# A change to a kernel

A Trainium2 kernel in raw Bass. Each change is traced through the code before it is run; then its result is given, and at the end why.

## The inputs

From the reference program:

~~~python
D_MODEL = 1024
BATCH = 1
SEQ = 1024
DEPTH = 1
A_HEADS = 4
A_QK_DIM = 64
A_WIDTH = A_HEADS * 2 * A_QK_DIM
Q_BLOCK = 128
N_BUCKETS = 32
MAX_DISTANCE = 128
B_HEADS = 4
B_HEAD_DIM = 64
B_WIDTH = B_HEADS * B_HEAD_DIM
B_DECAY_LORA = 64
B_AAA_LORA = 64
B_GATE_LORA = 128
B_LNX_EPS = 64e-5
C_GROUPS = 4
C_GROUP_DIM = 64
C_WIDTH = C_GROUPS * C_GROUP_DIM
CHUNK = 128
A_COLS = 3 * A_WIDTH
B_COLS = 3 * B_WIDTH + B_DECAY_LORA + B_AAA_LORA + B_GATE_LORA
C_COLS = 2 * C_WIDTH
IN_COLS = A_COLS + B_COLS + C_COLS
MIX_WIDTH = A_WIDTH + B_WIDTH + C_WIDTH
N_EXPERTS = 64
TOP_K = 8
N_GROUPS = 8
TOPK_GROUPS = 4
EXPERTS_PER_GROUP = N_EXPERTS // N_GROUPS
D_EXPERT = 256
D_SHARED = 256
ROUTED_SCALE = 2.5
EXPERT_BLOCK = 256
RMS_EPS = 1e-6
kernel_name = 'hybrid_diffattn_rwkv7_gmlp_moe_block'
~~~

The reference program's inputs, by name, type and shape:

~~~text
x: float32 [1, 1024, 1024]
c: float32 [1, 1024]
w_ada: float32 [1, 1024, 6144]
b_ada: float32 [1, 6144]
norm_pre_mix: float32 [1, 1024]
norm_post_mix: float32 [1, 1024]
norm_pre_ffn: float32 [1, 1024]
norm_post_ffn: float32 [1, 1024]
w_in: float32 [1, 1024, 3072]
w_out: float32 [1, 1024, 1024]
rel_bias_table: float32 [32, 4]
diff_lambda: float32 [1, 4, 64]
diff_subln: float32 [1, 128]
rwkv_mu: float32 [1, 1024]
rwkv_w0: float32 [1, 256]
rwkv_w2: float32 [1, 64, 256]
rwkv_a0: float32 [1, 256]
rwkv_a2: float32 [1, 64, 256]
rwkv_g2: float32 [1, 128, 256]
rwkv_k_k: float32 [1, 256]
rwkv_k_a: float32 [1, 256]
rwkv_r_k: float32 [1, 4, 64]
rwkv_lnx_g: float32 [1, 256]
rwkv_lnx_b: float32 [1, 256]
gmlp_ln_g: float32 [1, 256]
gmlp_ln_b: float32 [1, 256]
gmlp_w_s: float32 [1, 4, 128, 128]
gmlp_b_s: float32 [1, 4, 128]
router_w: float32 [1, 1024, 64]
router_bias: float32 [1, 64]
exp_w1: float32 [1, 64, 1024, 256]
exp_w3: float32 [1, 64, 1024, 256]
exp_w2: float32 [1, 64, 256, 1024]
shared_w1: float32 [1, 1024, 256]
shared_w3: float32 [1, 1024, 256]
shared_w2: float32 [1, 256, 1024]
~~~

## The kernel

This version passes the check below. Parts that the changes do not touch are left out, as marked.

~~~python
import concourse.bass as bass
from concourse import mybir
from contextlib import ExitStack
import math
import numpy as np
F32 = mybir.dt.float32
F32R = mybir.dt.float32r
ALU = mybir.AluOpType
ACT = mybir.ActivationFunctionType
AX = mybir.AxisListType
P = 128
D = 1024
S = 1024
NT = S // P
KC = D // P
# ... lines 16 to 18 left out
BH, BD = 4, 64
BW = BH * BD
# ... lines 21 to 33 left out
        self.eng, self.sem, self.n = eng, sem, 0
    def then(self, ins):
        self.n += 1
        ins.then_inc(self.sem, 1)
        self.eng.wait_ge(self.sem, self.n)
# ... lines 39 to 42 left out
def project(nc, io, dr, keep):
# ... lines 44 to 47 left out
    HALF = 2 * D
    GELU_AT = lambda t: 5 + 4 * t
    ADA_AT = [u for u in range(5, 6 * UNITS) if u % 5 in (0, 2, 4)][:2 * KC]
    with ExitStack() as ctx:
        sb = lambda n, s, dt=F32: ctx.enter_context(nc.sbuf_tensor(n, s, dt))
        spent = keep["spent"]
        def sem(n):
            spent.append(ctx.enter_context(nc.semaphore(n)))
            return spent[-1]
# ... lines 57 to 68 left out
        e_col, cond, one = sb("e_col", [P, KC]), sb("cond", [P, KC]), sb("one_col", [P, 1])
        scale, shift = sb("scale_col", [P, KC]), sb("shift_col", [P, KC])
        mod, modT = sb("mod_col", [P, 4 * KC]), sb("mod_rows", [4 * KC, P])
        xs, st = sb("x_stats", [P, 3, NT]), sb("z_stats", [P, 5])
        bank = [ctx.enter_context(nc.psum_tensor(f"pbank{n}", [P, BANK], F32)) for n in range(8)]
# ... lines 74 to 96 left out
        x_rstd, xn_ready, x_mm, hT_high, hT_low = sem("x_rstd"), sem("xn_ready"), sem("x_mm"), sem("hT_high_done"), sem("hT_low_done")
        high_done, low_done = sem("w_high_done"), sem("w_low_done")
# ... lines 99 to 111 left out
        def _(sp):
# ... lines 113 to 136 left out
            def store_yc(t):
                sp.wait_ge(yc_ready, t + 1)
                sp.dma_start(dr["ymix"][t * P:(t + 1) * P, AW + BW:D], yc[:]).then_inc(yc_out, 16)
# ... lines 140 to 152 left out
            sp.dma_start(dr["rows"][0, HALF:].rearrange("(n p) -> n p", p=P), modT[:]).then_inc(rows_out, 16)
# ... lines 154 to 157 left out
            for h in range(AH):
                src = bass.AP(by_dist.tensor, h * P * 3 * P + P - 1, [[3 * P - 1, P], [1, 2 * P]])
                sp.dma_start(keep["bias"][:, h, :], src).then_inc(bias_in, 16)
# ... lines 161 to 166 left out
        def _(pool):
            pool.wait_ge(x_mm, KC)
            for n in range(2 * KC):
# ... lines 170 to 172 left out
                pool.dma_start(ada_slot[n % 2], io["w_ada"][0][r * P:(r + 1) * P, HALF * (1 + n // KC):HALF * (2 + n // KC)]).then_inc(slot_in[n % 2], 16)
        @block.scalar
        def _(act):
# ... lines 176 to 178 left out
            act.activation(e_col[:], e_col[:], ACT.Exp, scale=-1.0).then_inc(c_exp, 1)
            def split(g, i):
                act.wait_ge(w_in[g % 2][i], g // 2 * 16 + 16)
                act.copy(w_high[g % 2][:, pieces[i], :], w_raw[g % 2][:, pieces[i], :]).then_inc(high_done, 1)
            for b in range(2):
# ... lines 184 to 188 left out
                act.activation(xs[:, 2, s], xs[:, 1, s], ACT.Exp, scale=-0.5).then_inc(x_rstd, 1)
                for k in range(KC):
# ... lines 191 to 193 left out
                    at, col, add = h_bank(b, k), scale[:, k:k + 1], shift[:, k:k + 1]
                    act.activation(hT[0][:, k, b * BANK:(b + 1) * BANK], at[:], ACT.Identity, scale=col, bias=add).then_inc(hT_high, 1)
                    if k % 2:
# ... lines 197 to 205 stand in the diff
                src = bank[u % RING]
                if g == Z:
# ... lines 208 to 224 left out
            for u in range(6 * UNITS):
# ... lines 226 to 232 left out
                if 0 <= t < NT and at == 0:
                    act.wait_ge(arg_ready, t + 1)
                    act.activation(zt[:], zt[:], ACT.Exp, scale=-1.0).then_inc(e_ready, 1)
                if 0 <= t < NT and at == 1:
# ... lines 237 to 239 left out
                    act.activation(st[:, 4:5], st[:, 3:4], ACT.Exp, scale=-0.5).then_inc(v_rstd, 1)
        @block.vector
        def _(dve):
            step = Steps(dve, dve_step)
            tt, ts, stt = dve.tensor_tensor, dve.tensor_scalar, dve.scalar_tensor_tensor
            dve.memset(one[:], 1.0).then_inc(ones_ready, 1)
# ... lines 246 to 253 left out
            def ada_add(part, k, src):
                a = acc[part % 2][:]
                if k == 0:
                    q = ts(a, src, cond[:, 0:1], None, ALU.mult)
                else:
# ... lines 259 to 267 stand in the diff
            stt(scale[:], scale[:], 1.0, cols[:, 48:56], ALU.add, ALU.mult).then_inc(mod_ready, 1)
            dve.wait_ge(mod_ready, 1)
            def low(g, i):
# ... lines 271 to 279 stand in the diff
                    if k % 2:
                        dve.wait_ge(full_ready, b * (KC // 2) + k // 2 + 1)
                        whole = full[k // 2]
                    else:
                        step.then(ts(zt[:], h_bank(b, k)[:], scale[:, k:k + 1], shift[:, k:k + 1], ALU.mult, ALU.add))
# ... lines 285 to 293 stand in the diff
                dve.wait_ge(proj_read, t + 1)
                step.then(tt(zt[:], z[:, t, :], z[:, t, :], ALU.mult))
                step.then(ts(zt[:], zt[:], GELU_3, GELU_1, ALU.mult, ALU.add))
                step.then(tt(zt[:], zt[:], z[:, t, :], ALU.mult))
                ts(zt[:], zt[:], -80.0, None, ALU.max).then_inc(arg_ready, 1)
            def gelu(t):
# ... lines 300 to 306 left out
                ts(v, v, st[:, 1:2], None, ALU.add).then_inc(var_in, 1)
# ... lines 308 to 344 left out
            dve.tensor_copy(table_b[:], table[:].unsqueeze(2).to_broadcast([N_BUCKETS + 1, AH, P])).then_inc(table_done, 1)
            def bias_of(h):
                dve.wait_ge(bias_mm, h + 1)
                step.then(dve.tensor_copy(st[:, 0:1], ps_s[:, 0:1]))
                ts(bias_rows[:, h, :], ps_s[:, 0:3 * P], st[:, 0:1], None, ALU.subtract).then_inc(bias_rows_ready, 1)
# ... lines 350 to 362 left out
        def _(pe):
# ... lines 364 to 373 left out
            def transpose_x(b, k):
                pe.wait_ge(xn_ready, 4 * b + 4)
                if b == 0 and k == KC - 1:
                    pe.wait_ge(mod_ready, 1)
                if b:
                    pe.wait_ge(hT_low, KC if k < 4 else KC + k - 3)
# ... lines 380 to 385 left out
            for u in range(6 * UNITS):
                g, n = u // UNITS, u % UNITS
                w = (w_high[g % 2], w_low[g % 2])
# ... lines 389 to 403 stand in the diff
                        else:
# ... lines 405 to 440 left out
def attend(nc, io, dr, keep):
    with ExitStack() as ctx:
# ... lines 443 to 445 left out
        def sem(n):
            spent.append(ctx.enter_context(nc.semaphore(n)))
            return spent[-1]
        ident, qT, kT, v, bias = keep["ident"], keep["qT"], keep["kT"], keep["v"], keep["bias"]
# ... lines 450 to 462 left out
        consts_in, zero_done, lam_dot, lam_exp, dve_step, act_step = (sem(n) for n in (
# ... lines 464 to 467 left out
        mixed, before = keep["mixed"], keep["pb_before"]
# ... lines 469 to 486 left out
        def _(sp):
# ... lines 488 to 490 left out
            sp.wait_ge(zero_done, 1)
            sp.dma_start(dr["pb"][0:1, :], zero[:]).then_inc(keep["rwkv_in"], 16)
            sp.wait_ge(keep["rwkv_in"], 16 * 16)
            for c in range(2):
                sp.dma_start(mixed[c][:], dr["pb"][c * P + 1:(c + 1) * P + 1, :]).then_inc(pb_first[c], 16)
                sp.dma_start(before[c][:], dr["pb"][c * P:(c + 1) * P, :]).then_inc(pb_first[c], 16)
# ... lines 497 to 502 left out
        def _(act):
# ... lines 504 to 520 left out
            def stats(i):
# ... lines 522 to 526 left out
                act.activation(s[:, 10:11], s[:, 9:10], ACT.Exp, scale=-0.5).then_inc(o_rstd, 1)
            for r in range(N + 3):
# ... lines 529 to 536 left out
                if r == 0:
                    act.wait_ge(lam_dot, 1)
                    act.activation(lam[:, 2:4], lam[:, 0:2], ACT.Exp).then_inc(lam_exp, 1)
        @block.vector
        def _(dve):
# ... lines 542 to 549 stand in the diff
                w = min(L, 2 * P)
                dve.wait_ge(s_mm, i + 1)
# ... lines 552 to 554 left out
                step.then(tt(near, near, bias[:, h, 2 * P - w:2 * P].unsqueeze(1).to_broadcast([P, 2, w]), ALU.add))
# ... lines 556 to 566 left out
            def combine(i):
# ... lines 568 to 573 left out
                stt(a[:, 0:L], p[i % 2][1][:, 0:L], s[:, 4:5], p[i % 2][0][:, 0:L], ALU.mult, ALU.add).then_inc(a_ready, 1)
            def normed(i):
# ... lines 576 to 578 left out
                stt(o[i % 2][:], ps_o[:, 0:P], st[i % 4][:, 10:11], gain[:], ALU.mult, ALU.mult).then_inc(o_ready, 1)
# ... lines 580 to 628 left out
class Chunk:
    def __init__(self, sb, j):
# ... lines 631 to 637 stand in the diff
        self.gm = f("grams", BH, 4, P)
        self.D, self.DT, self.off, self.inv = (f(n, BH, P) for n in ("diag", "diagT", "off", "inv_diagT"))
        self.rhs = f("rhs", 2, BW)
        self.Us, self.taT, self.Sc = f("U", BW), f("taT", 2, P), f("state_mid", 2, 2, BD)
        self.ys, self.yq, self.yo = f("y", BW), f("y_sq", BW), f("y_out", BW)
def rwkv_constants(nc, io, dr, keep, sp):
    pr = lambda n: io[n][0:1, :].partition_broadcast(P)
    k = keep["rwkv"]
    for dst, src in ((k["mu"][:], pr("rwkv_mu")), (k["wa0"][:, 0:BW], pr("rwkv_w0")), (k["wa0"][:, BW:], pr("rwkv_a0")),
# ... lines 647 to 653 stand in the diff
def rwkv(nc, io, dr, keep):
    HALF = math.exp(-0.5)
    with ExitStack() as ctx:
# ... lines 657 to 659 left out
        def sem(n):
            spent.append(ctx.enter_context(nc.semaphore(n)))
            return spent[-1]
        bank = [ctx.enter_context(nc.psum_tensor(f"bank{n}", [P, BANK], F32)) for n in range(8)]
        ident = keep["ident"]
        mu, wa0, k_k, k_a, r_k, lnx_g, lnx_b, wa2, g2, mask4, masks, cum_m, halves_m = (keep["rwkv"][n] for n in (
            "mu", "wa0", "k_k", "k_a", "r_k", "lnx_g", "lnx_b", "wa2", "g2", "mask4", "masks", "cum_m", "halves_m"))
        chunk = [Chunk(sb, j) for j in range(2)]
        mixed = keep["mixed"]
        assert nc.sbuf_base <= MIXED_AT
        sb("p_mixed", [P, (MIXED_AT - nc.sbuf_base) // 4 + 4 * B_COLS])
        gate = [sb(f"gate{j}", [P, BW]) for j in range(4)]
        stat = [sb(f"per_head{j}", [P, 8, BH]) for j in range(3)]
        fact = [sb(f"state_factors{j}", [P, 4]) for j in range(3)]
        pow2, pow4, pow8 = (sb(n, [P, 2, 2, 2, P]) for n in ("pow2", "pow4", "pow8"))
        St, one = sb("state", [P, 2, BD]), sb("one", [P, 1])
        pb_in, y_out = ([sem(f"{n}{j}") for j in range(2)] for n in ("pb_in", "y_out"))
# ... lines 677 to 684 stand in the diff
        ta_mm, taT_ready, Sc_ready, U_mm, U_ready, state_mm, state_ready, Y_mm, y_copy, y_var, y_rstd, y_ready = (sem(n) for n in (
            "ta_mm", "taT_ready", "Sc_ready", "U_mm", "U_ready", "state_mm", "state_ready", "Y_mm", "y_copy", "y_var", "y_rstd", "y_ready"))
        rk_ready, bonus, vb_ready = sem("rk_ready"), sem("bonus"), sem("vb_ready")
        h3 = lambda x: x.rearrange("p (h d) -> p h d", h=BH)
        hc = lambda h: slice(h * BD, (h + 1) * BD)
        half = lambda h: slice(64 * (h % 2), 64 * (h % 2) + 64)
        bc = lambda col: col.unsqueeze(2).to_broadcast([P, BH, BD])
# ... lines 692 to 705 left out
        here = lambda c: 0 <= c < NT
# ... lines 707 to 709 left out
        def _(sp):
            sp.wait_ge(keep["rwkv_in"], 16 * 16)
            sp.sem_inc(ready, 1)
            def store(c):
                sp.wait_ge(y_ready, c + 1)
                sp.dma_start(dr["ymix"][c * P:(c + 1) * P, AW:AW + BW], chunk[c % 2].yo[:]).then_inc(y_out[c % 2], 16)
# ... lines 716 to 736 left out
        def _(pool):
# ... lines 738 to 751 left out
            def bonus_product(c):
                w = chunk[c % 2]
                pool.wait_ge(operands, c + 1)
                step.then(tt(w.rk[:], mixed[c % 4][:, 0:BW], w.k2[:], ALU.mult))
                tt(w.rk[:], w.rk[:], r_k[:], ALU.mult).then_inc(rk_ready, 1)
            def bonus_value(c):
                w = chunk[c % 2]
# ... lines 759 to 766 stand in the diff
                if here(c + 3):
                    mix(c + 3)
# ... lines 769 to 772 left out
        def _(act):
# ... lines 774 to 782 stand in the diff
                    act.wait_ge(inv_mm, at_mm(c, k, e))
# ... lines 784 to 793 left out
            def decay(c):
                w = chunk[c % 2]
                act.wait_ge(cum_mm, c + 1)
                act.wait_ge(cx_ready, c + 1)
# ... lines 798 to 800 left out
                act.activation(fact[c % 3][:], bank[5][:, 0:4], ACT.Exp).then_inc(decays, 1)
            def kk_norm(c):
                s = stat[c % 3]
                act.wait_ge(kk_ss, c + 1)
                step.then(act.activation(s[:, 1, :], s[:, 0, :], ACT.Ln))
                act.activation(s[:, 2, :], s[:, 1, :], ACT.Exp, scale=-0.5).then_inc(kk_rstd, 1)
# ... lines 807 to 811 left out
            def copy_y(c):
# ... lines 813 to 815 left out
                act.copy(chunk[c % 2].ys[:], bank[7][:, 0:BW]).then_inc(y_copy, 1)
            def y_norm(c):
                s = stat[c % 3]
                act.wait_ge(y_var, c + 1)
                step.then(act.activation(s[:, 6, :], s[:, 5, :], ACT.Ln, scale=1.0 / BD, bias=keep["eps"][:, 2:3]))
# ... lines 821 to 827 stand in the diff
            def copy_gate(c):
# ... lines 829 to 831 left out
                act.copy(gate[c % 4][:], bank[7][:, 0:BW]).then_inc(g_ready, 1)
            def copy_X(c):
                act.wait_ge(X_mm, c + 1)
# ... lines 835 to 841 stand in the diff
                if here(c - 1):
# ... lines 843 to 874 left out
        def _(dve):
            step = Steps(dve, dve_step)
            tt, ts, stt = dve.tensor_tensor, dve.tensor_scalar, dve.scalar_tensor_tensor
# ... lines 878 to 888 left out
            def mix(c):
                w = chunk[c % 2]
                dve.wait_ge(pool_mix, c - 1)
                if c >= 4:
                    dve.wait_ge(Y_mm, c - 3)
                    dve.wait_ge(vb_ready, c - 3)
                tt(mixed[c % 4][:], w.prev[:], w.cur[:], ALU.add).then_inc(p_ready, 1)
            def lr_arguments(c):
                w, p = chunk[c % 2], mixed[c % 4]
# ... lines 898 to 915 stand in the diff
                step.then(tt(w.tmp[:], w.kk[:], w.kk[:], ALU.mult))
                step.then(dve.tensor_reduce(s[:, 3, :], h3(w.tmp[:]), AX.X, ALU.add))
                ts(s[:, 0, :], s[:, 3, :], 1e-24, None, ALU.max).then_inc(kk_ss, 1)
# ... lines 919 to 925 stand in the diff
                    dve.wait_ge(rk_ready, c - 1)
                step.then(stt(w.k2[:], w.wa[:, BW:], -1.0, k_a[:], ALU.add, ALU.mult))
                step.then(stt(w.k2[:], w.k2[:], 1.0, p[:, BW:2 * BW], ALU.add, ALU.mult))
                dve.wait_ge(kk_rstd, c + 1)
                step.then(tt(h3(w.kk[:]), h3(w.kk[:]), bc(s[:, 2, :]), ALU.mult))
                step.then(tt(w.tmp[:], w.kk[:], w.wa[:, BW:], ALU.mult))
            def operand(c):
                w, p = chunk[c % 2], mixed[c % 4]
                dve.wait_ge(decays, c + 1)
# ... lines 935 to 941 left out
                tt(w.ops[:, 2, :], w.k2[:], w.dec[:, 1, :], ALU.mult).then_inc(operands, 1)
# ... lines 943 to 950 left out
            def bonus_sum(c):
                dve.wait_ge(rk_ready, c + 1)
                dve.tensor_reduce(stat[c % 3][:, 4, :], h3(chunk[c % 2].rk[:]), AX.X, ALU.add).then_inc(bonus, 1)
# ... lines 954 to 965 left out
            def state_mid(c):
                f = fact[c % 3][:].rearrange("p (a b) -> p b a", b=2)[:, 0].unsqueeze(2).to_broadcast([P, 2, BD])
                Sc = chunk[c % 2].Sc
                dve.wait_ge(decays, c + 1)
# ... lines 970 to 976 left out
            def add_U(c):
                w = chunk[c % 2]
                dve.wait_ge(U_mm, c + 1)
                tt(w.Us[:], bank[6][:, 0:BW], w.rhs[:, 1, :], ALU.add).then_inc(U_ready, 1)
            def new_state(c):
# ... lines 982 to 984 left out
                for e in range(2):
                    q = tt(St[half(e)], w.Sc[half(e), :, e, :], pair(bank[6][half(e), 2 * P:2 * P + 2 * BD]), ALU.add)
                step.then(q)
                tt(St[:], St[:], f, ALU.mult).then_inc(state_ready, 1)
            def y_centre(c):
# ... lines 990 to 996 stand in the diff
                w, s = chunk[c % 2], stat[c % 3]
                dve.wait_ge(y_rstd, c + 1)
# ... lines 999 to 1010 stand in the diff
                    kk_square(c + 1)
# ... lines 1012 to 1054 left out
        def _(pe):
            mm = pe.matmul
            pe.wait_ge(ready, 1)
            def inverse(c, k):
                w = chunk[c % 2]
                for e in range(2):
# ... lines 1061 to 1106 left out
                        else:
                            q = mm(s2, power(pow8, 0), rhs, start=True, stop=True)
# ... lines 1109 to 1120 stand in the diff
                pe.wait_ge(inv_add, at_add(c, 7, 1))
                if here(c + 1):
# ... lines 1123 to 1126 left out
            def U(c):
# ... lines 1128 to 1130 left out
                if here(c + 2):
                    pe.wait_ge(wa_ready, c + 3)
# ... lines 1133 to 1152 left out
            def transpose_ops(c):
                w = chunk[c % 2]
                pe.wait_ge(operands, c + 1)
# ... lines 1156 to 1243 left out
E, F, TOP_K, NG, TOPK_GROUPS = 64, 256, 8, 8, 4
EG = E // NG
FC = F // P
# ... lines 1247 to 1249 left out
SLOTS, PREFETCHED = 4, 2
# ... lines 1251 to 1270 left out
def norm_route(nc, io, dr, keep):
    with ExitStack() as ctx:
        sb = lambda n, s, dt=F32: ctx.enter_context(nc.sbuf_tensor(n, s, dt))
        sem = lambda n: ctx.enter_context(nc.semaphore(n))
        cleared = keep["spent"]
        bank = [ctx.enter_context(nc.psum_tensor(f"rbank{n}", [P, BANK], F32)) for n in range(8)]
# ... lines 1277 to 1279 left out
        post, scale, shift = sb("post_scale", [P, D]), sb("scale2", [P, D]), sb("shift2", [P, D])
        e_bias = sb("router_bias", [P, E])
        ones, strict, before = sb("ones", [P, P]), sb("strict", [P, P]), sb("group_before", [P, NG, NG])
# ... lines 1283 to 1293 left out
        consts_in, weights_in, zero_done, zero_out, dve_step, act_step = (sem(n) for n in (
# ... lines 1295 to 1452 left out
        def _(dve):
            step = Steps(dve, dve_step)
            tt, ts, stt = dve.tensor_tensor, dve.tensor_scalar, dve.scalar_tensor_tensor
# ... lines 1456 to 1715 left out
def experts(nc, io, dr, keep):
    I32 = mybir.dt.int32
    DE = D + E
    with ExitStack() as ctx:
        sb = lambda n, s, dt=F32: ctx.enter_context(nc.sbuf_tensor(n, s, dt))
        sem = lambda n: ctx.enter_context(nc.semaphore(n))
# ... lines 1722 to 1724 left out
        w13 = raw[:, :, 0:2 * KC * F].rearrange("p s (a k f) -> p s a k f", a=2, k=KC)
        w2 = raw[:, :, 2 * KC * F:].rearrange("p s (k d) -> p s k d", k=FC)
# ... lines 1727 to 1740 left out
        w13_in, w2_in = keep["w13_in"], keep["w2_in"]
# ... lines 1742 to 1754 left out
        def _(sp):
            def load(e, s, turn, after):
                if after is not None:
                    sp.wait_ge(w_low, sp.value_load(tab[0:1, 3, bass.ds(after, 1)], min_val=4, max_val=4 * BLOCKS))
                if after is not None or s >= PREFETCHED:
# ... lines 1760 to 1779 stand in the diff
                sp.wait_ge(w_low, sp.value_load(tab[0:1, 3, E - SLOTS + 1 + half:E - SLOTS + 2 + half], min_val=4, max_val=4 * BLOCKS))
                for t in range(4 * half, 4 * half + 4):
                    sp.dma_start(keep["x2"][half][:, t % 4, :], dr["x2"][t * P:(t + 1) * P, :]).then_inc(keep["x2_in"][half], 16)
# ... lines 1783 to 1809 left out
        def _(act):
# ... lines 1811 to 1816 left out
            def split(n, par):
                e, w = entry(act, 0, n, E - 1), entry(act, 1, n, SLOTS - 1)
                act.wait_ge(w13_ready, e + 1)
                for which, k in PIECES:
                    act.copy(w13_s[par][0][:, which, k], w13[:, bass.ds(w, 1), which, k].squeeze(1)).then_inc(w_high, 1)
# ... lines 1822 to 1844 left out
        def _(dve):
# ... lines 1846 to 1855 left out
            def x_rest(n, j):
                dve.wait_ge(x_copied, n + 1)
                dve.tensor_tensor(xT[1][:, 0:4, :], ps_x[0][:].rearrange("p (k n) -> p k n", k=4), xT[0][:, 0:4, :], ALU.subtract)
                dve.tensor_tensor(xT[1][:, 4:8, :], ps_x[1][:].rearrange("p (k n) -> p k n", k=4), xT[0][:, 4:8, :], ALU.subtract).then_inc(x_low, 1)
# ... lines 1860 to 1869 left out
            with dve.Fori(0, TURNS) as i:
                with dve.If(nb > i * 4):
                    for j in range(4):
# ... lines 1873 to 1875 left out
                        dve.tensor_copy(aT[:], ps_a[:, 0:F].rearrange("p (k n) -> p k n", k=FC)).then_inc(aT_ready, 1)
# ... lines 1877 to 1885 left out
        def _(pe):
            nb = n_blocks(pe)
            pe.sem_inc(dn_mm, 1)
            def x_transpose(n, j, turn):
                pe.wait_ge(xg_in[j], turn * 16 + 16)
# ... lines 1891 to 1904 left out
            with pe.Fori(0, TURNS) as i:
                with pe.If(nb > i * 4):
                    for j in range(4):
# ... lines 1908 to 1918 left out
                        for n in range(2):
                            for k in range(FC):
                                q = pe.matmul(ps_y[n][:], aT[:, k, :], w2[:, bass.ds(w, 1), k, n * BANK:(n + 1) * BANK].squeeze(1),
                                              start=(k == 0), stop=(k == FC - 1))
                        q.then_inc(dn_mm, 1)
def load_up(eng, io, keep, e, s):
# ... lines 1925 to 1938 stand in the diff
        sem = lambda n: ctx.enter_context(nc.semaphore(n))
        post = keep["post2"]
# ... lines 1941 to 1956 left out
        def _(act):
            load_exp_and_ln(nc, act)
            step = Steps(act, act_step)
            for t in range(NT):
# ... lines 1961 to 1963 left out
                act.activation(st[:, t, 2:3], st[:, t, 1:2], ACT.Exp, scale=-0.5).then_inc(rstd, 1)
# ... lines 1965 to 1978 left out
def constants():
# ... lines 1980 to 1987 left out
    mid = P // 2 - 1
    return {
        "c_ident": f(s == t),
        "c_upper": f(s <= t),
# ... lines 1992 to 1998 stand in the diff
        "c_thresholds": f(np.broadcast_to([-1] + [P * n for n in range(1, S // P)], (E, 8))),
        "c_iota_b": f(np.arange(NB)[None, :]),
        "c_slot_step": f(np.broadcast_to([[(e + 1) % SLOTS - e % SLOTS] for e in range(E)], (E, P))),
        "c_iota_p": f(np.arange(P)[None, :]),
        "c_ids": f(np.arange(NT)[None, :] * P + np.arange(P)[:, None]),
        "c_iota_c": f(np.arange(P)[:, None]),
# ... lines 2005 to 2011 stand in the diff
        sb = lambda n, s: ctx.enter_context(nc.sbuf_tensor(n, s, F32))
        keep = {"spent": [], "ident": sb("ident", [P, P]), "upper": sb("upper", [P, P]), "eps": sb("eps", [P, 4])}
        consts_in = ctx.enter_context(nc.semaphore("masks_in"))
# ... lines 2015 to 2030 left out
            keep["bias"] = nc.alloc_sbuf_tensor_at("bias", [P, AH, 2 * P], F32, offset=BIAS_AT)
# ... lines 2032 to 2037 left out
                keep["rwkv"][n] = nc.alloc_sbuf_tensor_at(n, s, F32, offset=at)
                at += 4 * math.prod(s[1:])
            keep["mixed"] = [nc.alloc_sbuf_tensor_at(f"p_mixed{j}", [P, B_COLS], F32, offset=MIXED_AT + j * B_COLS * 4) for j in range(4)]
# ... lines 2041 to 2051 left out
        for n in ("w13_in", "w2_in"):
            keep[n] = [ctx.enter_context(nc.semaphore(f"{n}{s}")) for s in range(SLOTS)]
# ... lines 2054 to 2070 left out
def kernel(**inputs):
# ... lines 2072 to 2074 left out
    arrays, io = {}, {}
    for name, a in [(n, np.ascontiguousarray(inputs[n])) for n in _INS] + list(constants().items()):
        arrays[f"in_{name}"] = a
        io[name] = nc.dram_tensor(f"in_{name}", a.shape, mybir.dt.from_np(a.dtype), kind="ExternalInput").ap()
# ... lines 2079 to 2092 left out
~~~

## The check

Each version is built for the chip and then run in the instruction-level simulator with its race detector on. The run must end, and the outputs must be finite and agree with the reference within bounds. A version can fail by a data race, a semaphore race, a deadlock, NaN or inf, wrong values, a read of memory that it has not written, or a refusal by the build. The simulator fills memory that was never written with NaN and refuses most reads of bytes that still belong to an earlier tile.

## Change 1, to the kernel above

~~~diff
--- before.py
+++ after.py
@@ -197,9 +197,8 @@
                         if b:
                             act.wait_ge(hT_low, k + 1)
                         act.activation(full[k // 2], at[:], ACT.Identity, scale=col, bias=add).then_inc(full_ready, 1)
-                if b == 0:
-                    for i in range(4):
-                        split(0, i)
+                        if b == 0:
+                            split(0, k // 2)
             def evacuate(u):
                 g, n = u // UNITS, u % UNITS
                 act.wait_ge(proj_mm, u + 1)
@@ -259,9 +258,14 @@
                     q = stt(a, src, cond[:, k:k + 1], a, ALU.mult, ALU.add)
                 q.then_inc(ada_sum, 1)
                 dve.wait_ge(ada_sum, part * KC + k + 1)
+            def normalize_x(b):
+                dve.wait_ge(x_rstd, b + 1)
+                for t in range(4 * b, 4 * b + 4):
+                    ts(x[t], x[t], xs[:, 2, t:t + 1], None, ALU.mult).then_inc(xn_ready, 1)
             for k in range(KC):
                 dve.wait_ge(ada_in[k], 16)
                 ada_add(0, k, ada_first[k])
+            normalize_x(0)
             dve.wait_ge(ada_mm, 1)
             step.then(tt(shift[:], ps_m[:, 0:KC], cols[:, 0:KC], ALU.add))
             step.then(tt(scale[:], ps_m[:, KC:2 * KC], cols[:, KC:2 * KC], ALU.add))
@@ -271,9 +275,8 @@
                 dve.wait_ge(high_done, g * 4 + i + 1)
                 tt(w_low[g % 2][:, pieces[i], :], w_raw[g % 2][:, pieces[i], :], w_high[g % 2][:, pieces[i], :], ALU.subtract).then_inc(low_done, 1)
             for b in range(2):
-                dve.wait_ge(x_rstd, b + 1)
-                for t in range(4 * b, 4 * b + 4):
-                    ts(x[t], x[t], xs[:, 2, t:t + 1], None, ALU.mult).then_inc(xn_ready, 1)
+                if b:
+                    normalize_x(b)
                 for k in range(KC):
                     s = slice(b * BANK, (b + 1) * BANK)
                     dve.wait_ge(hT_high, b * KC + k + 1)
@@ -285,9 +288,8 @@
                         whole = zt[:]
                     tt(hT[1][:, k, s], whole, hT[0][:, k, s], ALU.subtract).then_inc(hT_low, 1)
                     dve.wait_ge(hT_low, b * KC + k + 1)
-                if b == 0:
-                    for i in range(4):
-                        low(0, i)
+                    if b == 0 and k % 2:
+                        low(0, k // 2)
             dve.wait_ge(wsT_mm, 1)
             tt(w_sT[:], ps_m[:].rearrange("p (g n) -> p g n", g=CG), upper[:].unsqueeze(1).to_broadcast([P, CG, P]), ALU.mult).then_inc(wsT_done, 1)
             def gelu_arg(t):
@@ -389,15 +391,17 @@
                 if u in (1, 3):
                     for k in range(2 * u - 2, 2 * u + 2):
                         transpose_x(1, k)
-                if u == 0:
-                    pe.wait_ge(hT_low, KC)
                 if u == 4:
                     pe.wait_ge(hT_low, 2 * KC)
-                if n == 0:
+                if n == 0 and u:
                     pe.wait_ge(low_done, g * 4 + 4)
                 if u >= RING:
                     pe.wait_ge(proj_read, u - RING + 1)
                 for k in range(KC):
+                    if u == 0:
+                        pe.wait_ge(hT_low, k + 1)
+                        if k % 2 == 0:
+                            pe.wait_ge(low_done, k // 2 + 1)
                     for i, (a, b) in enumerate(PASSES):
                         if g < Q:
                             lhs, rhs = hT[a][:, k, n * P:(n + 1) * P], w[b][:, k, :]
@@ -542,8 +546,8 @@
             step = Steps(dve, dve_step)
             tt, ts, stt = dve.tensor_tensor, dve.tensor_scalar, dve.scalar_tensor_tensor
             dve.memset(zero[:], 0.0)
-            dve.memset(keep["rwkv"]["wa2"][64:128, BW:], 0.0)
-            dve.memset(keep["rwkv"]["wa2"][0:64, 0:BW], 0.0).then_inc(zero_done, 1)
+            dve.memset(keep["rwkv"]["wa2"][0:64, BW:], 0.0)
+            dve.memset(keep["rwkv"]["wa2"][64:128, 0:BW], 0.0).then_inc(zero_done, 1)
             def row_max(i):
                 h, n = ITEMS[i]
                 L = (n + 1) * P
@@ -631,7 +635,7 @@
         f = lambda n, *s: sb(f"{n}{j}", [P, *s])
         self.cur, self.prev = f("pb_cur", B_COLS), f("pb_prev", B_COLS)
         self.lr, self.lrT = f("low_rank", 2 * P), f("low_rankT", 2 * P)
-        self.wa, self.cx = f("w_a", 2 * BW), f("cum_before", BW)
+        self.wa, self.lw, self.cx = f("w_a", 2 * BW), f("log_decay", BW), f("cum_before", BW)
         self.kk, self.k2, self.tmp, self.rk, self.vb = (f(n, BW) for n in ("kk", "k2", "tmp", "r_k2", "v_bonus"))
         self.dec, self.ops = f("decays", 3, BW), f("operands", 3, BW)
         self.arT, self.bkT = f("arT", 2, 2, P), f("bkT", 2, 2, P)
@@ -647,7 +651,7 @@
                      (k["k_k"][:], pr("rwkv_k_k")), (k["k_a"][:], pr("rwkv_k_a")),
                      (k["r_k"][:], io["rwkv_r_k"].rearrange("l a b -> l (a b)").partition_broadcast(P)),
                      (k["lnx_g"][:], pr("rwkv_lnx_g")), (k["lnx_b"][:], pr("rwkv_lnx_b")),
-                     (k["wa2"][64:128, 0:BW], io["rwkv_w2"][0]), (k["wa2"][0:64, BW:], io["rwkv_a2"][0]), (k["g2"][:], io["rwkv_g2"][0]),
+                     (k["wa2"][0:64, 0:BW], io["rwkv_w2"][0]), (k["wa2"][64:128, BW:], io["rwkv_a2"][0]), (k["g2"][:], io["rwkv_g2"][0]),
                      (k["mask4"][:], io["c_mask4"]), (k["masks"][:], io["c_masks"]), (k["cum_m"][:], io["c_cum"]),
                      (k["halves_m"][:], io["c_halves"])):
         sp.dma_start(dst, src).then_inc(keep["rwkv_in"], 16)
@@ -677,8 +681,8 @@
         dve_step, act_step, pool_step, w_out_in, ready = (sem(n) for n in ("rwkv_dve_step", "rwkv_act_step", "rwkv_pool_step", "w_out_in", "rwkv_ready"))
         pool_mix, p_ready, lr_args, lr_sig, lr_ready, lr_mm, lrT_ready, lora_mm, g_ready = (sem(n) for n in (
             "pool_mix", "p_ready", "lr_args", "lr_sig", "lr_ready", "lr_mm", "lrT_ready", "lora_mm", "g_ready"))
-        wa_ready, wa_sig, cum_mm, cx_ready, kk_ss, kk_rstd, decays, operands = (sem(n) for n in (
-            "wa_ready", "wa_sig", "cum_mm", "cx_ready", "kk_ss", "kk_rstd", "decays_ready", "operands_ready"))
+        wa_ready, wa_sig, lw_ready, cum_mm, cx_ready, kk_ss, kk_rstd, decays, operands = (sem(n) for n in (
+            "wa_ready", "wa_sig", "lw_ready", "cum_mm", "cx_ready", "kk_ss", "kk_rstd", "decays_ready", "operands_ready"))
         ops_mm, opsT_ready, gram_mm, masked, A_mm, X_mm, X_ready, DT_ready, off_ready, inv_ready = (sem(n) for n in (
             "ops_mm", "opsT_ready", "gram_mm", "masked", "A_mm", "X_mm", "X_ready", "DT_ready", "off_ready", "inv_ready"))
         inv_mm, inv_copy, inv_add = sem("inv_mm"), sem("inv_copy"), sem("inv_add")
@@ -759,8 +763,7 @@
                 pool.wait_ge(bonus, c + 1)
                 if c >= 2:
                     pool.wait_ge(y_ready, c - 1)
-                step.then(tt(h3(w.vb[:]), h3(mixed[c % 4][:, 2 * BW:3 * BW]), bc(stat[c % 3][:, 4, :]), ALU.mult))
-                tt(w.vb[:], w.vb[:], lnx_b[:], ALU.add).then_inc(vb_ready, 1)
+                tt(h3(w.vb[:]), h3(mixed[c % 4][:, 2 * BW:3 * BW]), bc(stat[c % 3][:, 4, :]), ALU.mult).then_inc(vb_ready, 1)
             for c in range(-1, NT):
                 if here(c + 1):
                     bonus_product(c + 1)
@@ -774,9 +777,9 @@
             load_exp_and_ln(nc, act)
             step = Steps(act, act_step)
             def sigmoid(x, done):
-                step.then(act.activation(x, x, ACT.Exp, scale=-1.0))
-                step.then(act.activation(x, x, ACT.Ln, bias=one[:]))
-                act.activation(x, x, ACT.Exp, scale=-1.0).then_inc(done, 1)
+                step.then(act.activation(x[:], x[:], ACT.Exp, scale=-1.0))
+                step.then(act.activation(x[:], x[:], ACT.Ln, bias=one[:]))
+                act.activation(x[:], x[:], ACT.Exp, scale=-1.0).then_inc(done, 1)
             def copy_pow(c, k):
                 dst = (pow2, pow4, pow8, None, pow2, pow4, pow8)[k]
                 for e in range(2):
@@ -821,7 +824,7 @@
                 act.activation(s[:, 7, :], s[:, 6, :], ACT.Exp, scale=-0.5).then_inc(y_rstd, 1)
             def lr_sigmoid(c):
                 act.wait_ge(lr_args, c + 1)
-                sigmoid(chunk[c % 2].lr[:, 64:256], lr_sig)
+                sigmoid(chunk[c % 2].lr, lr_sig)
             def copy_lrT(c):
                 act.wait_ge(lr_mm, c + 1)
                 act.copy(chunk[c % 2].lrT[:], bank[6][:, 0:2 * P]).then_inc(lrT_ready, 1)
@@ -835,7 +838,7 @@
                 act.copy(chunk[c % 2].rhs[:, 1, :], bank[7][:, BW:2 * BW]).then_inc(X_ready, 1)
             def wa_sigmoid(c):
                 act.wait_ge(wa_ready, c + 1)
-                sigmoid(chunk[c % 2].wa[:], wa_sig)
+                sigmoid(chunk[c % 2].wa, wa_sig)
             for c in range(-2, NT + 1):
                 if here(c):
                     copy_pow(c, 0)
@@ -898,18 +901,23 @@
                 if c >= 2:
                     dve.wait_ge(p_ready, c - 1)
                     dve.wait_ge(lr_mm, c - 1)
-                dve.tensor_copy(w.lr[:, 0:64], p[:, 3 * BW + 64:3 * BW + 128])
-                ts(w.lr[:, 64:128], p[:, 3 * BW:3 * BW + 64], 2.0, -80.0, ALU.mult, ALU.max)
+                ts(w.lr[:, 0:64], p[:, 3 * BW:3 * BW + 64], 2.0, -80.0, ALU.mult, ALU.max)
+                ts(w.lr[:, 64:128], p[:, 3 * BW + 64:3 * BW + 128], 0.0, None, ALU.mult)
                 ts(w.lr[:, 128:256], p[:, 3 * BW + 128:], -80.0, None, ALU.max).then_inc(lr_args, 1)
             def lr_values(c):
-                w = chunk[c % 2]
+                w, p = chunk[c % 2], mixed[c % 4]
                 dve.wait_ge(lr_sig, c + 1)
-                stt(w.lr[:, 64:128], w.lr[:, 64:128], 2.0, one[:].to_broadcast([P, 64]), ALU.mult, ALU.subtract).then_inc(lr_ready, 1)
+                ts(w.lr[:, 0:64], w.lr[:, 0:64], 2.0, -1.0, ALU.mult, ALU.add)
+                dve.tensor_copy(w.lr[:, 64:128], p[:, 3 * BW + 64:3 * BW + 128]).then_inc(lr_ready, 1)
             def wa_argument(c):
                 w = chunk[c % 2]
                 dve.wait_ge(lora_mm, c + 1)
                 step.then(tt(w.wa[:], bank[6][:], wa0[:], ALU.add))
                 ts(w.wa[:], w.wa[:], -80.0, None, ALU.max).then_inc(wa_ready, 1)
+            def log_decay(c):
+                w = chunk[c % 2]
+                dve.wait_ge(wa_sig, c + 1)
+                ts(w.lw[:], w.wa[:, 0:BW], -HALF, None, ALU.mult).then_inc(lw_ready, 1)
             def kk_square(c):
                 w, p, s = chunk[c % 2], mixed[c % 4], stat[c % 3]
                 step.then(tt(w.kk[:], p[:, BW:2 * BW], k_k[:], ALU.mult))
@@ -919,7 +927,7 @@
             def cum_before(c):
                 w = chunk[c % 2]
                 dve.wait_ge(cum_mm, c + 1)
-                stt(w.cx[:], w.wa[:, 0:BW], HALF, bank[4][:, 0:BW], ALU.mult, ALU.add).then_inc(cx_ready, 1)
+                tt(w.cx[:], bank[4][:, 0:BW], w.lw[:], ALU.subtract).then_inc(cx_ready, 1)
             def key(c):
                 w, p, s = chunk[c % 2], mixed[c % 4], stat[c % 3]
                 if c >= 2:
@@ -990,7 +998,8 @@
                 w, s = chunk[c % 2], stat[c % 3]
                 dve.wait_ge(y_copy, c + 1)
                 step.then(dve.tensor_reduce(s[:, 3, :], h3(w.ys[:]), AX.X, ALU.add))
-                step.then(stt(h3(w.ys[:]), bc(s[:, 3, :]), -1.0 / BD, h3(w.ys[:]), ALU.mult, ALU.add))
+                step.then(ts(s[:, 3, :], s[:, 3, :], -1.0 / BD, None, ALU.mult))
+                step.then(tt(h3(w.ys[:]), h3(w.ys[:]), bc(s[:, 3, :]), ALU.add))
                 step.then(tt(w.yq[:], w.ys[:], w.ys[:], ALU.mult))
                 dve.tensor_reduce(s[:, 5, :], h3(w.yq[:]), AX.X, ALU.add).then_inc(y_var, 1)
             def y_final(c):
@@ -999,12 +1008,15 @@
                 dve.wait_ge(vb_ready, c + 1)
                 step.then(tt(h3(w.ys[:]), h3(w.ys[:]), bc(s[:, 7, :]), ALU.mult))
                 step.then(tt(w.ys[:], w.ys[:], lnx_g[:], ALU.mult))
+                step.then(tt(w.ys[:], w.ys[:], lnx_b[:], ALU.add))
                 step.then(tt(w.ys[:], w.ys[:], w.vb[:], ALU.add))
                 dve.wait_ge(g_ready, c + 1)
                 if c >= 2:
                     dve.wait_ge(y_out[c % 2], c // 2 * 16)
                 tt(w.yo[:], w.ys[:], gate[c % 4][:], ALU.mult).then_inc(y_ready, 1)
             for c in range(-2, NT + 2):
+                if here(c + 1):
+                    log_decay(c + 1)
                 if here(c - 1):
                     state_mid(c - 1)
                 if here(c + 1):
@@ -1109,12 +1121,12 @@
                     q.then_inc(inv_mm, 1)
             def cum(c):
                 w = chunk[c % 2]
-                pe.wait_ge(wa_sig, c + 1)
+                pe.wait_ge(lw_ready, c + 1)
                 if c:
                     pe.wait_ge(off_ready, c)
-                mm(bank[4][:, 0:BW], cum_m[:], w.wa[:, 0:BW], start=True, stop=True)
+                mm(bank[4][:, 0:BW], cum_m[:], w.lw[:], start=True, stop=True)
                 for a in range(2):
-                    q = mm(bank[5][:, 2 * a:2 * a + 2], w.wa[:, a * P:(a + 1) * P], halves_m[:], start=True, stop=True)
+                    q = mm(bank[5][:, 2 * a:2 * a + 2], w.lw[:, a * P:(a + 1) * P], halves_m[:], start=True, stop=True)
                 q.then_inc(cum_mm, 1)
             def transpose_ta(c):
                 w = chunk[c % 2]
@@ -1760,20 +1772,20 @@
                     load_up(sp, io, keep, e, s)
                 if after is not None or s:
                     before = (s - 1) % SLOTS
-                    sp.wait_ge(w2_in[before], turn * 32 + (32 if s else 0))
+                    sp.wait_ge(w2_in[before], turn * 16 + (16 if s else 0))
                     sp.sem_inc(w2_ready, 1)
                 if after is not None:
                     sp.wait_ge(dn_mm, sp.value_load(tab[0:1, 2, bass.ds(after, 1)], min_val=1, max_val=BLOCKS) + 1)
                 if after is not None or s >= PREFETCHED:
                     load_down(sp, io, keep, e, s)
-                sp.wait_ge(w13_in[s], turn * 64 + 64)
+                sp.wait_ge(w13_in[s], turn * 32 + 32)
                 sp.sem_inc(w13_ready, 1)
             for s in range(SLOTS):
                 load(s, s, 0, None)
             with sp.Fori(1, E // SLOTS) as i:
                 for s in range(SLOTS):
                     load(i * SLOTS + s, s, i, i * SLOTS + s - SLOTS)
-            sp.wait_ge(w2_in[SLOTS - 1], E // SLOTS * 32)
+            sp.wait_ge(w2_in[SLOTS - 1], E // SLOTS * 16)
             sp.sem_inc(w2_ready, 1)
             sp.dma_start(keep["post2"][:], dr["rows"][:, 5 * D:6 * D].partition_broadcast(P)).then_inc(keep["post_in"], 16)
             for half in range(2):
@@ -1925,14 +1937,11 @@
     w13 = keep["w_experts"][:, s, 0:2 * KC * F].rearrange("p (a k f) -> p a k f", a=2, k=KC)
     for which, name in enumerate(("exp_w1", "exp_w3")):
         view = io[name][0].rearrange("e (p k) f -> e p k f", p=P)[bass.ds(e, 1)].squeeze(0)
-        for half in range(2):
-            k = slice(half * KC // 2, (half + 1) * KC // 2)
-            eng.dma_start(w13[:, which, k], view[:, k, :]).then_inc(keep["w13_in"][s], 16)
+        eng.dma_start(w13[:, which], view).then_inc(keep["w13_in"][s], 16)
 def load_down(eng, io, keep, e, s):
     w2 = keep["w_experts"][:, s, 2 * KC * F:].rearrange("p (k d) -> p k d", k=FC)
     view = io["exp_w2"][0].rearrange("e (p k) d -> e p k d", p=P)[bass.ds(e, 1)].squeeze(0)
-    for half in range(FC):
-        eng.dma_start(w2[:, half], view[:, half, :]).then_inc(keep["w2_in"][s], 16)
+    eng.dma_start(w2, view).then_inc(keep["w2_in"][s], 16)
 def finish(nc, io, dr, keep, out):
     with ExitStack() as ctx:
         sb = lambda n, s: ctx.enter_context(nc.sbuf_tensor(n, s, F32))
@@ -1992,7 +2001,7 @@
         "c_onehot": onehot,
         "c_mask4": f(np.stack([upper, s <= t, upper, s <= t], 1)),
         "c_masks": f(np.stack(masks, 1)),
-        "c_cum": f(-math.exp(-0.5) * ((s <= t).astype(int) - (s <= mid).astype(int))),
+        "c_cum": f((s <= t).astype(int) - (s <= mid).astype(int)),
         "c_ones": f(np.ones((P, P))),
         "c_strict": f(upper),
         "c_before": f(np.broadcast_to(np.tril(np.ones((NG, NG)), -1), (P, NG, NG))),
@@ -2005,7 +2014,7 @@
         "c_empty": f(S + np.arange(P)[:, None]),
         "c_lists": f(np.broadcast_to(S + np.arange(P)[None, :], (E * LISTS + 1, P))),
         "c_list_at": f(np.arange(E)[None, :] * S + 1),
-        "c_halves": f(-math.exp(-0.5) * np.concatenate([s <= mid, s > mid], 1)),
+        "c_halves": f(np.concatenate([s <= mid, s > mid], 1)),
     }
 def build(nc, io, out, dr):
     with ExitStack() as ctx:
~~~

### Trace

1. Hunks in the diff's order.
   - ACT: `split(0, k // 2)` moves inside odd k of b = 0; touches `w_high[0]`, `high_done`.
   - DVE: `normalize_x` is defined and called for b = 0 before `ada_mm`; touches `x[0..3]`, `xn_ready`.
   - DVE: `normalize_x(1)` only when b = 1.
   - DVE: `low(0, k // 2)` moves inside odd k; `w_low[0]`, `low_done`.
   - PE: unit 0 waits per k on `hT_low` and `low_done`.
   - `wa2` memsets and DMAs swap partition halves.
   - `Chunk` gains `lw` [P, 256]; new semaphore `lw_ready`.
   - Pool `bonus_value` drops the `lnx_b` add.
   - ACT `sigmoid` slices inside; both callers pass tensors, and `lr` is passed whole.
   - DVE `lr_arguments`, `lr_values`, new `log_decay`, `cum_before`, `y_centre`, `y_final`, loop head.
   - PE `cum` reads `lw`. Expert loads: one DMA in place of two, waits halved. `c_cum` and `c_halves` lose the factor.

2. ACT and DVE interleave, b = 0. ACT at k = 1: `hT_high` reaches 2, `full_ready` 1, then `split(0, 0)` waits only `w_in` and makes `high_done` 1. DVE at k = 1: waits `hT_high` 2, `full_ready` 1, makes `hT_low` 2, then `low(0, 0)` waits `high_done` 1. At k = 7 the values are 8, 4, 8 and `high_done` 4. ACT never waits for `low` here, and its b = 0 steps do not wait on `hT_low`. No cycle arises, and the totals at the end of b = 0 equal the old ones.

3. Can `normalize_x(0)` before `dve.wait_ge(ada_mm, 1)` block? It waits `x_rstd` 1. The printed DVE lines between the old and new positions are only the shift and scale arithmetic, so no statistic comes from there. ACT's lines 184 to 188 are left out; whether they wait for `mod_ready` cannot be read. The printed `scale` and `shift` reads are in the later k loop. PE cannot have needed `xn_ready` before `ada_mm`, since the passing code would then have stopped. `xn_ready` 4 merely arrives sooner. PE's wait on `mod_ready` at k = 7 still guards the last h bank. Pool's slot loads wait `x_mm` KC, which follows the transposes and so the in-place writes.

4. PE unit 0. The removed `hT_low >= KC` also protected PSUM: unit 0 writes `bank[0]` while DVE may still be reading h banks for larger k. Is bank 0 already free after `hT_low >= 1`? `h_bank` is left out. Evidence: `transpose_x(1, k)` waits KC for k < 4 and KC + k - 3 for k = 4..7 (9 to 12), so b = 1 cycles over four banks. The b = 0, k = 7 bank waits `mod_ready`, which follows the reads of `ps_m`. Both fit h_bank(0, k) = bank k, with bank 0 read last by the k = 0 `ts` before `hT_low` 1; ACT's read made `hT_high` 1, which DVE waited for. Unit 1 writes its bank after unit 0's k = 7 wait, i.e. `hT_low` 8. No fault is shown.

5. Operands of unit 0: k = 0 needs `low_done` 1, k = 2 needs 2, k = 6 needs 4; `low` i covers `pieces[i]`, whose definition is left out but with four pieces over KC = 8 matches `k // 2`. `hT_low` k + 1 implies `hT_high` k + 1. Group 0 later units follow in PE order; `n == 0 and u` skips only group 0, already waited to 4. Units 8, 16 and so on keep theirs.

6. `wa2`: zeroed blocks [0:64, BW:] and [64:128, 0:BW]; loaded blocks [0:64, 0:BW] and [64:128, BW:]. All four quadrants have one writer and do not overlap. The matching `lr` columns: 0:64 is now `2.0 * p` for the decay, 64:128 the a-values. After transposition rows 0:64 meet w2 and 64:128 meet a2. Consistent.

7. `lr` values. Columns 64:128 become p * 0 = 0; Exp gives 1, Ln(1 + 1) = 0.69, Exp(-0.69) = 0.5: finite. `lr_values` waits `lr_sig`, turns 0:64 into 2s - 1 and copies p into 64:128 with `lr_ready` on the last. The two write disjoint columns and run on DVE, whose queue the Trainium skill describes as strict FIFO. The copy reads `mixed[c % 4]`, next overwritten by chunk c + 4 after `Y_mm` of chunk c, which depends on this lr. Closed.

8. Decay arithmetic. Before: cum = (-h·M)·s; now M·(-h·s), the same. `cum_before`: old cum + h·s, new cum - lw = cum + h·s. `c_halves` the same. `lw` is SBUF and `bank[4]` one PSUM input, which the Trainium skill's PSUM page allows for VectorE.

9. `lw` hazards. Write for chunk c at `log_decay(c)`; PE reads after `lw_ready` c + 1; DVE `cum_before(c)` reads after `cum_mm` c + 1, which follows that, so the same-engine read-after-write has a semaphore in between. Rewrite for c + 2: `cum_before(c)` already waited `cum_mm` c + 1, covering PE's reads. `key` still sees `wa_sig` through `log_decay`. Count at the last chunk: `lw_ready` 8, cum(7) waits 8.

10. Does `log_decay(c + 1)` at the head of a DVE trip deadlock? Trip -2 skips; trip -1 waits `wa_sig` 1, needing `wa_argument(0)` in trip -2. The call's place is left out. `U(c)` waits `wa_ready` c + 3 and DVE's `state_mid(c - 1)` sits in trip c, so U(c - 1) in that trip needs `wa_argument(c + 1)`; this fits a call one trip earlier. The ACT order around `wa_sigmoid` is also left out: a wait there on chunk c - 1's `Sc_ready` chain would close a cycle, since `state_mid(c - 1)` now follows `log_decay`. Nothing printed shows such an order; this is the main open risk.

11. Space. `lw` adds 1,024 B per chunk, 2,048 B in total, below `assert nc.sbuf_base <= MIXED_AT`. `MIXED_AT` is left out and the chunks alone hold 108,544 B, so the margin cannot be formed. The padding tensor absorbs any growth that passes the assert, and nothing after it moves. One semaphore more is small against the 256 on the core, of which some are reserved.

12. Layer norm: `vb` = v·bonus, then `y_final` adds `lnx_b` and `vb`; the sum is unchanged. `vb_ready` still rises once per chunk, and reuse waits `y_ready` c - 1. `y_centre` scales the sum by -1/64, waits, then adds: same result, each step waited.

13. Experts. `load_up` gives 2 × 16 = 32 per turn, `load_down` 16. Turn 0, s = 1: `w2_in[0]` waits 16. Turn 5, s = 0: `w2_in[3]` waits 80, five loads. Last: 16 × 16 = 256. `w13_in` at turn 15: 512. The next turn's load is issued only after the previous full count, so no partial increments of another turn can satisfy a wait. Whole `w13[:, which]` is [P, 8, 256] against a [P, 8, 256] view; `w2` is [P, 2, 1024] on both sides.

14. Weighing. Values, counts and reuse of new buffers close. The riskiest new access is unit 0's write to `bank[0]`, closed by `pe.wait_ge(hT_low, k + 1)` if bank k holds h tile k. The unseen DVE/ACT call order and `MIXED_AT` margin remain as possible deadlock or refusal, neither supported by a printed line. The forecast is a pass.

Verdict before the run: it passes the check (chance of passing: 82 in 100).

### Result

The version passed the check. It also gave the right result on a Trainium2 chip.

## Why change 1 passed

A near version produced NaN or inf:

~~~text
NonfiniteError: y_sq0 has 12302 nonfinite elements, 37.542724609375%
~~~

From that version to this one (the hunks that bear on the fault; 13 others are left out):

~~~diff
--- before.py
+++ after.py
@@ -636,5 +636,5 @@
         self.cur, self.prev = f("pb_cur", B_COLS), f("pb_prev", B_COLS)
         self.lr, self.lrT = f("low_rank", 2 * P), f("low_rankT", 2 * P)
-        self.wa, self.cx = f("w_a", 2 * BW), f("cum_before", BW)
+        self.wa, self.lw, self.cx = f("w_a", 2 * BW), f("log_decay", BW), f("cum_before", BW)
         self.kk, self.k2, self.tmp, self.rk, self.vb = (f(n, BW) for n in ("kk", "k2", "tmp", "r_k2", "v_bonus"))
         self.dec, self.ops = f("decays", 3, BW), f("operands", 3, BW)
@@ -682,6 +682,6 @@
         pool_mix, p_ready, lr_args, lr_sig, lr_ready, lr_mm, lrT_ready, lora_mm, g_ready = (sem(n) for n in (
             "pool_mix", "p_ready", "lr_args", "lr_sig", "lr_ready", "lr_mm", "lrT_ready", "lora_mm", "g_ready"))
-        wa_ready, wa_sig, cum_mm, cx_ready, kk_ss, kk_rstd, decays, operands = (sem(n) for n in (
-            "wa_ready", "wa_sig", "cum_mm", "cx_ready", "kk_ss", "kk_rstd", "decays_ready", "operands_ready"))
+        wa_ready, wa_sig, lw_ready, cum_mm, cx_ready, kk_ss, kk_rstd, decays, operands = (sem(n) for n in (
+            "wa_ready", "wa_sig", "lw_ready", "cum_mm", "cx_ready", "kk_ss", "kk_rstd", "decays_ready", "operands_ready"))
         ops_mm, opsT_ready, gram_mm, masked, A_mm, X_mm, X_ready, DT_ready, off_ready, inv_ready = (sem(n) for n in (
             "ops_mm", "opsT_ready", "gram_mm", "masked", "A_mm", "X_mm", "X_ready", "DT_ready", "off_ready", "inv_ready"))
@@ -915,4 +915,8 @@
                 step.then(tt(w.wa[:], bank[6][:], wa0[:], ALU.add))
                 ts(w.wa[:], w.wa[:], -80.0, None, ALU.max).then_inc(wa_ready, 1)
+            def log_decay(c):
+                w = chunk[c % 2]
+                dve.wait_ge(wa_sig, c + 1)
+                ts(w.lw[:], w.wa[:, 0:BW], -HALF, None, ALU.mult).then_inc(lw_ready, 1)
             def kk_square(c):
                 w, p, s = chunk[c % 2], mixed[c % 4], stat[c % 3]
@@ -924,5 +928,5 @@
                 w = chunk[c % 2]
                 dve.wait_ge(cum_mm, c + 1)
-                stt(w.cx[:], w.wa[:, 0:BW], HALF, bank[4][:, 0:BW], ALU.mult, ALU.add).then_inc(cx_ready, 1)
+                tt(w.cx[:], bank[4][:, 0:BW], w.lw[:], ALU.subtract).then_inc(cx_ready, 1)
             def key(c):
                 w, p, s = chunk[c % 2], mixed[c % 4], stat[c % 3]
@@ -1010,4 +1016,6 @@
                 tt(w.yo[:], w.ys[:], gate[c % 4][:], ALU.mult).then_inc(y_ready, 1)
             for c in range(-2, NT + 2):
+                if here(c + 1):
+                    log_decay(c + 1)
                 if here(c - 1):
                     state_mid(c - 1)
@@ -1114,10 +1122,10 @@
             def cum(c):
                 w = chunk[c % 2]
-                pe.wait_ge(wa_sig, c + 1)
+                pe.wait_ge(lw_ready, c + 1)
                 if c:
                     pe.wait_ge(off_ready, c)
-                mm(bank[4][:, 0:BW], cum_m[:], w.wa[:, 0:BW], start=True, stop=True)
+                mm(bank[4][:, 0:BW], cum_m[:], w.lw[:], start=True, stop=True)
                 for a in range(2):
-                    q = mm(bank[5][:, 2 * a:2 * a + 2], w.wa[:, a * P:(a + 1) * P], halves_m[:], start=True, stop=True)
+                    q = mm(bank[5][:, 2 * a:2 * a + 2], w.lw[:, a * P:(a + 1) * P], halves_m[:], start=True, stop=True)
                 q.then_inc(cum_mm, 1)
             def transpose_ta(c):
~~~

It holds because the decay factor moved whole. The change strips `-math.exp(-0.5)` from `c_cum` and `c_halves`. The new `ts(w.lw[:], w.wa[:, 0:BW], -HALF, None, ALU.mult)` puts it back, and both matmuls in `cum` read `w.lw`. `cum_before` then subtracts `w.lw`, which adds `HALF` times the sigmoid as before. `lw_ready` orders write and read. The rule is algebra in the code.

The near version still multiplies `w.wa[:, 0:BW]` by `cum_m` and `halves_m`. Its diff to this version has no hunk for `c_cum` or `c_halves`, so those are already without the factor. Its log decay is therefore the positive sigmoid instead of -0.607 times it. The exponents have the wrong sign: `fact` grows instead of shrinking, and a decay ratio across a 128-row chunk can reach about e^127 where sigmoids are near 1, beyond fp32. The message shows only `y_sq0` (`w.yq` of `chunk[0]`), with 12302 of 32768 elements nonfinite. The first bad instruction is not named.

The original kernel had the same `w.wa` matmuls, protected by the factor inside the constants.

The trace in hindsight. The forecast was right. Step 8 decided it: "cum = (-h·M)·s; now M·(-h·s), the same". Step 9 closed the new buffer's reuse against PE's reads. Steps 3, 4, 5, 10 and 11 rested partly on left-out lines: ACT's early waits, `h_bank`, `pieces`, the call order of DVE and ACT, and `MIXED_AT`. The passing run settles the doubts about deadlock at the head of the DVE loop, about the early write to `bank[0]`, and about space. The trace did not say how large the damage would be had only one side of the scaling moved.

To carry over. When a scale factor moves between constant matrices and an operand, check every matmul that reads those constants and the step that adds back the current row. Confirm that each product carries the factor and its sign exactly once.
